# A change to a kernel

A Trainium2 kernel in raw Bass. Each change is traced through the code before it is run; then its result is given, and at the end why.

## The inputs

From the reference program:

~~~python
D_MODEL = 1024
BATCH = 1
SEQ = 1024
DEPTH = 1
DN_HEAD_DIM = 128
DN_WIDTH = D_MODEL // 2
DN_HEADS = DN_WIDTH // DN_HEAD_DIM
SHORT_CONV = 4
GLA_VAL_DIM = 128
GLA_WIDTH = D_MODEL - DN_WIDTH
GLA_HEADS = GLA_WIDTH // GLA_VAL_DIM
GLA_KEY_DIM = GLA_VAL_DIM // 2
GLA_GATE_RANK = 16
GLA_TAU = 16.0
MIX_WIDTH = DN_WIDTH + GLA_WIDTH
IN_SPLITS = (DN_WIDTH, DN_WIDTH, DN_WIDTH, DN_WIDTH, DN_HEADS, DN_HEADS,
             GLA_HEADS * GLA_KEY_DIM, GLA_HEADS * GLA_KEY_DIM, GLA_WIDTH, GLA_WIDTH, GLA_GATE_RANK)
IN_WIDTH = sum(IN_SPLITS)
CHUNK = 64
D_FF = 2816
FFN_CONV = 3
ALPHA = (2.0 * DEPTH) ** 0.25
BETA_INIT = (8.0 * DEPTH) ** -0.25
EPS = 1e-6
_first_inputs = first_inputs
_narrow_inputs = first_inputs
N_ATTN_HEADS = 8
HEAD_DIM = 64
ATTN_WIDTH = N_ATTN_HEADS * HEAD_DIM
N_RG_BLOCKS = 8
RG_WIDTH = 512
RG_BLOCK = RG_WIDTH // N_RG_BLOCKS
MIX_WIDTH_2 = ATTN_WIDTH + RG_WIDTH
IN_COLS = 3 * ATTN_WIDTH + 2 * RG_WIDTH
BAND_BLOCK = 64
CONV_WIDTH = 4
def setup_inputs(seed=0):
    out = dict(first_inputs(seed))
    for name, value in second_inputs(seed + 1).items():
        if name != "x":
            out[name + "_2"] = value
    return out
def setup_inputs(seed=0):
    import zlib
    import numpy as np
    out = dict(_drawn_inputs(seed))
    spreads = {}
    factors = {'norm_mix_g_2': 2.737,
     'conv_b_2': 3.43,
     'rg_a_b_2': 8.0,
     'rg_x_b_2': 8.0,
     'norm_cross_g_2': 8.0,
     'norm_mem_g_2': 8.0,
     'norm_mlp_g_2': 8.0}
    for name, (base, spread) in spreads.items():
        noise = np.random.default_rng([zlib.crc32(name.encode()), seed]).standard_normal(out[name].shape)
        drawn = base * np.exp(spread * noise) if base else spread * noise
        out[name] = __import__('jax').numpy.asarray(drawn.astype(out[name].dtype))
    for name, factor in factors.items():
        out[name] = (out[name] * factor).astype(out[name].dtype)
    return out
~~~

## The kernel

This version passes the check below. Parts that the changes do not touch are left out, as marked.

~~~python
import math
from contextlib import ExitStack
import concourse.bass as bass
from concourse import mybir
F32 = mybir.dt.float32
F32R = mybir.dt.float32r
I32 = mybir.dt.int32
ALU = mybir.AluOpType
ACT = mybir.ActivationFunctionType
AX = mybir.AxisListType.X
P = 128
BANK = 512
D = 1024
KD = D // P
T = 1024
# ... lines 16 to 20 left out
GLA_K = 64
# ... lines 22 to 25 left out
GC = 64
# ... lines 27 to 30 left out
HEADS, HD = 8, 64
RADIUS = 64
MEM = 256
PAIRS, CLASSES, WINDOW = HEADS // 2, 4, 256
# ... lines 35 to 56 left out
    def new(self, name, *key, step=1):
        sem = self.sem(name)
        self.total[name] += step
        assert (name, *key) not in self.seen, (name, *key)
        self.seen[(name, *key)] = key[0] + 1 if name.startswith("bank") else self.total[name]
        return sem, step
    def at(self, name, *key):
        if self.known is None:
            return self.sem(name), 1
        return self.sem(name), self.known[(name, *key)]
# ... lines 67 to 69 left out
    def wait_ge(self, name, *key):
        sem, value = self.signals.at(name, *key)
        if self.passed.get(name, 0) < value:
            self.passed[name] = value
            self.engine.wait_ge(sem, value)
    def new(self, name, *key, step=1):
        return self.signals.new(name, *key, step=step)
# ... lines 77 to 97 left out
def half(h):
    return slice(h * BANK, (h + 1) * BANK)
# ... lines 100 to 116 left out
def token_products(k, stage, w, c0, halves, n_k, n_tiles=NT, scale=None):
    for h in halves:
        for k0 in range(0, n_k, 2):
            rows = None if scale is None else (scale, h)
# ... lines 121 to 150 left out
    out, at = [], [-lag * n for n in range(len(steps))]
# ... lines 152 to 172 left out
    for delay, step in steps:
# ... lines 174 to 199 left out
def piece_steps(k, stage, w, c0, c, ring, after=(), halves=range(HALVES)):
# ... lines 201 to 220 left out
def schedule(k):
# ... lines 222 to 234 left out
        for delay, step in ada_steps(k, part, tuple(range(8))):
# ... lines 236 to 243 left out
    for step in turns:
# ... lines 245 to 276 left out
        for step in steps:
# ... lines 278 to 287 left out
    fill = []
# ... lines 289 to 294 left out
    fill, done = spaced(fill), 0
# ... lines 296 to 322 left out
    def rows(tiles):
        return [lambda n=n: k.unit("norm_scale_rows", 1, n) for n in tiles]
# ... lines 325 to 345 left out
    for step in late:
# ... lines 347 to 349 left out
    for step in f3:
        step()
    for step in rows((6, 7)):
# ... lines 353 to 355 left out
    k.unit("rows_add", 1, (6, 7))
    for n in range(2):
        up(0, n, first[n], 1)
    for i in range(NFF // 2):
# ... lines 360 to 368 left out
        ps = [k.panel("down", (i, h), rows_of(w_down, i * 2 * P, 2 * P, h * BANK, BANK), True, (1, h)) for h in range(2)]
# ... lines 370 to 381 left out
        for step in applies("norm_mem", (0, 1)):
# ... lines 383 to 385 left out
    for step in feats("norm_mem", (0, 1), tuple(range(8))):
# ... lines 387 to 394 left out
    def cv(k0):
        p = k.panel("cv", (0, k0), rows_of(d["w_cv_2"][0], k0 * P, 2 * P, 0, BANK), False)
# ... lines 397 to 409 left out
    for step in ln_a[:2]:
        step()
    ck(1)
    for step in ln_a[2:]:
# ... lines 414 to 417 left out
    k.unit("keep", 0)
    for step in ln_b[:2]:
        step()
    ck(3)
    for step in mix_a:
        step()
    for step in ln_b[2:]:
# ... lines 425 to 427 left out
    for step in mf_a:
# ... lines 429 to 432 left out
    k.unit("keep", 1)
    for step in mix_b:
# ... lines 435 to 438 left out
    for step in mf_b:
# ... lines 440 to 442 left out
    for i in range(4):
# ... lines 444 to 448 left out
        else:
            first = [k.panel("v", (0, k0), rows_of(w_in2, k0 * P, 2 * P, 1024, BANK), True) for k0 in range(0, KD, 2)]
# ... lines 451 to 461 left out
    for k0 in range(0, KD, 2):
        p = first[k0 // 2]
        k.unit("to_tokens", "v", 0, k0, KD, tuple(range(NT)), p, used=p, last=("v", 0, NT - 1) if k0 == KD - 2 else None)
    k.unit("masks_load")
# ... lines 466 to 477 stand in the diff
        k.unit("turn", t)
    def weigh(t):
        k.banks.take(("weigh", t), (6, 7))
        k.unit("weigh", t)
    def out_turn(b):
        for pair in (2 * (b // 2), 2 * (b // 2) + 1):
            for side in range(2):
                k.banks.take(("out_turn", pair, b % 2, side), (6, 7))
            k.unit("out_turn", b, pair, b % 2)
    for t in range(AHEAD):
        score(t)
    k.unit("weights", 0)
    for t in range(len(k.steps)):
        if t + AHEAD < len(k.steps):
            score(t + AHEAD)
# ... lines 493 to 505 left out
    made = [k.panel("w_out", (0, h, 0), rows_of(d["w_out_2"][0], 0, 2 * P, h * BANK, BANK), True) for h in range(2)]
    for c in range(4):
        k.unit("mix_split", c, 0)
# ... lines 509 to 516 left out
    for c in range(4, 8):
        k.unit("mix_split", c, 0)
    def last_split():
        out_turn(3)
        for c in (0, 1, 4, 5, 6, 7, 2, 3):
            k.unit("mix_split", c, 1)
# ... lines 523 to 545 left out
    made = [k.panel("w_co", (0, h, k0), rows_of(d["w_co_2"][0], k0 * P, 2 * P, h * BANK, BANK), True)
# ... lines 547 to 591 left out
    for i in range(NFF2 // 4):
# ... lines 593 to 604 left out
        for u in range(2):
            ps = [k.panel("mlp_out", (i, u, h), rows_of(w_mo, (i * 4 + u * 2) * P, 2 * P, h * BANK, BANK), True)
# ... lines 607 to 644 left out
def norm_features(k, s, tiles, ring, chunks):
# ... lines 646 to 649 left out
    k.unit("norm_features", s, tiles, chunks)
def memory(k, nc, stack):
    names = {}
    def place(name, shape, dt=F32, at=None):
        nonlocal top
        size = 4
        for n in shape[1:]:
            size *= n
        size = -(-size // 32) * 32
        if at is None:
            at, top = top, top + size
        names[name] = names.get(name, 0) + 1
        unique = name if names[name] == 1 else f"{name}_{names[name]}"
        assert at + size <= limit, (name, at, size)
        return nc.alloc_sbuf_tensor_at(unique, list(shape), dt, offset=at)
# ... lines 665 to 684 left out
    rows = top
# ... lines 686 to 690 left out
    k.ft, k.mixed = place("ft", [P, KD, T]), place("mixed", [P, 8, T])
    after_ft = start + 4 * KD * T
    k.v_feat, k.g_v = place("v_feat", [P, 4, T]), place("g_v", [P, NT, BANK])
    k.xhat0 = place("xhat_ln0", [P, NT, D], at=after_ft)
    k.x_in = place("x_in", [P, NT, D], at=after_ft + 4 * 8 * T)
# ... lines 696 to 698 left out
    k.pre = [place(f"conv_in{n}", [P, 3 + T]) for n in range(2)]
    top = second + 8 * D + 256
    k.g_qk, k.cum = place("g_qk", [P, 4, T]), place("cum", [P, 2, T])
    k.length = place("length", [P, T], at=top)
    k.cum_tmp = place("cum_tmp", [P, 2, BANK])
    k.rab, k.keep, k.w_g2 = place("rab", [RANK + 8, T]), place("keep", [P, BANK]), place("w_g2", [RANK, 2 * P])
# ... lines 705 to 709 left out
    k.z = place("z", [P, 4, T])
    k.state = place("state", [P, H4, P], at=rows)
    k.mod_part = place("mod_part", [P, BANK], at=rows + 4 * BANK * 3)
    k.mod_first = [place(f"mod_first{n}", [P, BANK], at=late + 4 * BANK * n) for n in range(4)]
    k.delta = []
    for u in range(2):
# ... lines 716 to 722 left out
        t.at, t.vtok = place(f"at{u}", [P, H4, P]), place(f"vtok{u}", [P, H4, P], at=rows + 4 * BANK * (1 + u))
# ... lines 724 to 729 left out
    k.ang, k.turns = place("ang", [P, BANK], at=early(0, 2048)), place("turns", [P, BANK], at=early(1, 0))
    k.cos_w, k.sin_w = place("cos_out", [P, BANK], at=early(2, 64)), place("sin_out", [P, BANK], at=early(2, 2048 + 64))
    k.masks_w = place("masks_out", [P, 5, WINDOW], at=early(3, 64))
    k.dist_i = place("dist_i", [P, 3, WINDOW], I32, at=early(4, 1024 + 64))
    k.dist, k.near = place("dist", [P, 3, WINDOW], at=early(5, 64)), place("near", [P, 3, WINDOW], at=early(6, 64))
    k.count, k.pos_i = place("count", [P, 2, WINDOW], at=early(6, 3072 + 64)), place("pos_i", [P, BANK], I32, at=early(7, 1024 + 64))
    k.resid = place("resid", [P, NT, D], at=limit - 4 * NT * D)
    whole, limit = limit, limit - 4 * NT * D
    def at(blocks, more=0):
        return start + 4 * D * blocks + more
    k.xhat = [place(f"xhat{n}", [P, D], at=at(25 + n, 256)) for n in range(4)]
    k.feat_part = [place(f"feat_part{n}", [P, BANK], at=at(29, 256 + 4 * BANK * n)) for n in range(2)]
    k.square = place("square", [P, D], at=late + 8 * D)
    k.gated = place("gated", [P, BANK], at=late + 8 * D)
    k.mod_last = place("mod_last", [P, BANK], at=late + 8 * D + 4 * BANK)
    k.ft2 = [place(f"ft_{n}", [P, KD, T], F32R, at=at(b)) for n, b in (("hi", 0), ("lo", 12))]
    k.ffn_hid = [[place(f"ffn_hid{n}_{x}", [P, T], F32R, at=at(8 + 2 * n + m)) for m, x in enumerate(("hi", "lo"))]
                 for n in range(2)]
    k.ffn_conv = [place(f"ffn_conv{n}", [P, T], at=at(20 + n)) for n in range(2)]
    k.ffn_in = [place(f"ffn_in{n}", [P, 3 + T], at=at(22 + n, 32 * n)) for n in range(2)]
# ... lines 750 to 752 left out
    k.ft4 = [k.ft2[0], place("ftx_lo", [P, KD, T], F32R, at=at(16))]
    k.mix2 = place("mix2", [P, 8, T], at=at(8))
    k.gates_w = place("gates_w", [P, 4, 4, P], at=rows)
    top = at(24)
    k.u_in = place("u_in", [P, 3 + T])
    top = at(25, 256)
    k.uc, k.h_f = place("uc", [P, T]), place("h_fwd", [P, T])
    k.ra = [place(f"gate_a{z}", [P, T]) for z in range(2)]
    k.ri, k.th, k.a_ = ([place(f"{n}{z}", [P, T]) for z in range(2)] for n in ("gate_x", "th", "a_coef"))
    k.wrapped = [place(f"wrapped_{x}", [P, KD, P], F32R) for x in ("hi", "lo")]
    k.cos, k.sin = place("cos", [P, T], at=rows), place("sin", [P, T], at=rows + 4 * T)
    k.t_cos, k.t_sin = (place(n, [P, BANK], at=late + 8 * D + 4 * BANK * j) for j, n in enumerate(("t_cos", "t_sin")))
    top = at(24)
    k.v_near = place("v_near", [P, NT, HEADS, HD + 1])
    k.v_class = place("v_class", [P, CLASSES, 2, HEADS, HD + 1])
# ... lines 768 to 773 stand in the diff
    k.row_stat = [place(f"row_stat{n}", [P, 2, 8, 2, 4], at=at(7, 512 * n)) for n in range(2)]
    k.least, k.weight = place("least", [P, 8, 4], at=at(7, 1024)), place("weight", [P, 8, 4], at=at(7, 1152))
    k.factor, k.part = place("factor", [P, 2, 8, 4], at=at(7, 1280)), place("part", [P, 2, 8, 4], at=at(7, 1536))
    k.mix_hi, k.mix_lo = place("mix_hi", [P, 8, T], F32R, at=at(30, 512)), place("mix_lo", [P, 8, T], F32R, at=at(8))
    k.high_more = [place(f"panel_more{n}", [P, D], F32R, at=x) for n, x in enumerate((at(24), at(29, 256)))]
    k.ft5, k.c_q = [k.ft2[0], k.mix_lo], place("c_q", [P, CROSS, T], at=at(30, 512))
    k.k_mem, k.v_mem = place("k_mem", [P, CROSS, MEM], at=late), place("v_mem", [P, MEM // P, BANK], at=late + 4 * D)
# ... lines 781 to 783 left out
    k.p_tc = [place(f"p_tc{n}", [P, MEM // P, BANK]) for n in range(2)]
    k.mix_co = [place(f"mix_co_{x}", [P, CROSS, T], F32R, at=at(4 * n)) for n, x in enumerate(("hi", "lo"))]
    k.high_co = [place(f"panel_co{n}", [P, D], F32R, at=at(8 + n)) for n in range(CROSS)]
    k.ft3 = [place(f"ftm_{n}", [P, KD, T], F32R, at=at(b)) for n, b in (("hi", 0), ("lo", 30))]
    k.mlp_hid = [[place(f"mlp_hid{n}_{x}", [P, T], F32R, at=at((8, 10, 24, 26)[n] + m)) for m, x in enumerate(("hi", "lo"))]
                 for n in range(4)]
    k.high3 = [place(f"panelm_hi{n}", [P, D], F32R, at=at(12 + n)) for n in range(SPLITS)]
    k.mlp_act = [place(f"mlp_act{n}", [P, BANK], at=late + 4 * BANK * n) for n in range(2)]
    k.mlp_sq = [place(f"mlp_square{n}", [P, BANK], at=late + 4 * BANK * (2 + n)) for n in range(2)]
    k.bank = [stack.enter_context(nc.psum_tensor(f"bank{n}", [P, BANK], F32)) for n in range(8)]
class Shared(Kernel):
    def __init__(self, nc, dram, known, stack):
        self.nc, self.dram, self.stack = nc, dram, stack
        self.signals, self.banks = Signals(nc, stack, known), Banks()
# ... lines 798 to 809 left out
        for name in VECTORS:
            rows, at, n, done = flat_rows(dram[name]), self.first_col[name], dram[name].size() // P, 0
            while done < n:
                t, row = divmod(at + done, P)
                take = min(n - done, P - row)
                self.loads.append((t, row, take, rows[done:done + take, :]))
# ... lines 816 to 845 left out
    def unit(self, name, *args, used=None, last=None):
        if used is not None:
            self.release[used] = last
            self.last_use[used] = len(self.order)
        self.order.append((name, args, used))
    def passed(self, p, index, high=False):
        before = self.high_before[p] if high else self.slot_before[p]
# ... lines 853 to 860 left out
        before = (part, 0) if n else {GT_A: None, SH_F: (GT_A, 1), SC_F: (SH_F, 1)}[part]
# ... lines 862 to 876 left out
class Program(Lane):
# ... lines 878 to 882 left out
    def filled(self, *key):
        b, n = self.k.banks.uses[key]
        return f"bank{b}_filled", n
# ... lines 886 to 924 left out
    def run(self, steps):
        for index, (name, args, used) in enumerate(self.k.order):
            self.before(index, used)
            if name in steps:
                steps[name](*args)
def others(name):
    return [n for n in ("PE", "DVE", "ACT", "POOL", "SP") if n != name]
def tensor_program(k):
    te = k.nc.tensor
# ... lines 934 to 939 left out
    def fill(ins, *key):
        ins.then_inc(*pe.new(*pe.filled(*key)))
    def barrier(n):
        te.drain().then_inc(*pe.new("PE_phase", n))
        for name in others("PE"):
            pe.wait_ge(f"{name}_phase", n)
    def vectors():
        pe.wait_ge("constants", "ident")
# ... lines 948 to 951 left out
    def ada(i, n, k2, p):
# ... lines 953 to 956 left out
        for kk in range(2):
            c = 2 * k2 + kk
            rows = slice(c % 4 * 32, c % 4 * 32 + 32)
# ... lines 960 to 975 left out
    def norm_features(s, tiles, chunks):
# ... lines 977 to 1077 left out
    def delta(n, s):
# ... lines 1079 to 1087 left out
        elif s == "scores":
            pe.wait_ge("conv_silu", 11, 1)
            pe.wait_ge("unit_length", 7)
# ... lines 1091 to 1136 left out
        elif s == "out":
# ... lines 1138 to 1140 left out
            for h in range(H4):
                te.matmul(ps[:, tile(h)], k.state[:, h, :], t.q[:, h, :], start=True, stop=False)
                m = te.matmul(ps[:, tile(h)], t.vnew[:, h, :], t.at[:, h, :], start=False, stop=True)
# ... lines 1144 to 1146 left out
        elif s == "norm":
            pe.wait_ge("delta_act", n, "square")
            ps = free("delta", n, "rms")
            fill(te.matmul(ps[:], k.ones[:], words(t.sq), start=True, stop=True), "delta", n, "rms")
    def length(c):
        for h in range(HALVES):
            pe.wait_ge("length_squares", c, h)
            ps = free("length", c, h)
            fill(te.matmul(ps[:], k.ones[:], k.length[:, half(h)], start=True, stop=True), "length", c, h)
    def gla_gates(h):
        pe.wait_ge("gate2_loaded")
        pe.wait_ge(*pe.evicted("rab", h))
        for c in range(2):
            ps = free("gate2", c, h)
            fill(te.matmul(ps[:], k.w_g2[:, c * P:(c + 1) * P], k.rab[0:RANK, half(h)], start=True, stop=True),
                 "gate2", c, h)
    def gla(n, s):
        if s == "scores":
# ... lines 1165 to 1167 left out
            for h in range(4):
                m = te.matmul(ps[:, tile(h)], k.k_inv[:, h, :], k.g_qk[:, h // 2, tile(n)], start=True, stop=True)
# ... lines 1170 to 1172 left out
            for pr in range(2):
                m = te.transpose(ps[:, tile(pr)], k.kd[:, pr, :], k.ident[:])
            fill(m, "gla", n, "kt")
        elif s == "values":
# ... lines 1177 to 1179 left out
            for h in range(4):
                m = te.matmul(ps[:, tile(h)], k.g_v[:, n, tile(h)], k.at_g[:, h, :], start=(h == 0), stop=False)
            pe.wait_ge(*pe.evicted("gla", n, "kt"))
            banks = [free("gla", n, f"add{c}") for c in range(2)]
            for pr in range(2):
                for c in range(2):
                    rows, cols = slice(c * GC, (c + 1) * GC), slice(pr * 2 * P, (pr + 1) * 2 * P)
                    m = te.matmul(banks[c][:, cols], k.kd_tok[rows, pr, :], k.g_v[rows, n, cols], start=True, stop=True)
                    if pr:
                        fill(m, "gla", n, f"add{c}")
        elif s.startswith("state"):
# ... lines 1191 to 1196 left out
            for h in range(4):
                m = te.matmul(ps[:, h * P + c * GC:h * P + (c + 1) * GC], k.st_g[:, h, :],
# ... lines 1199 to 1204 left out
        elif s == "norm":
            pe.wait_ge("gla_act", n, "square")
            ps = free("gla", n, "rms")
            fill(te.matmul(ps[:], k.ones[:], words(k.sq_g), start=True, stop=True), "gla", n, "rms")
# ... lines 1209 to 1239 left out
    def rglru(i):
        pe.wait_ge("gates_loaded", 7)
        pe.wait_ge("rglru_dve", i, "uc")
        for z in range(2):
            for ty in range(2):
                for h in range(HALVES):
                    ps = free("rg_gate", i, z, ty, h)
                    fill(te.matmul(ps[:], k.gates_w[:, i, ty * 2 + z, :], k.uc[:, half(h)], start=True, stop=True),
                         "rg_gate", i, z, ty, h)
    def score(t):
        b, pair, hf, j = k.steps[t]
        n = 4 * hf + j
        pe.wait_ge("rope_sum", "rk", pair, 1)
        first = n * P - HD
        near = [(first, 0, WINDOW)]
        if n == 0:
            near = [(T - HD, 0, HD), (0, HD, WINDOW - HD)]
        elif n == NT - 1:
            near = [(first, 0, WINDOW - HD), (0, WINDOW - HD, HD)]
        banks = [free("score", t, hb) for hb in range(2)]
        heads = [slice(hb * HD, (hb + 1) * HD) for hb in range(2)]
        for k0, c0, count in near:
# ... lines 1262 to 1270 stand in the diff
            ps = free("turn", t, hb)
            for kk in range(4):
                m = te.transpose(ps[:, tile(kk)], k.scores[(2 * t + hb) % len(k.scores)][:, tile(kk)], k.ident[:])
            fill(m, "turn", t, hb)
    def weigh(t):
        b, pair, hf, j = k.steps[t]
        n = 4 * hf + j
# ... lines 1278 to 1281 left out
        for hb in range(2):
            pe.wait_ge(*pe.evicted("turn", t, hb))
            for side in range(2):
                for c in range(2):
                    v = k.v_class[:, j, c, 2 * pair + hb, :] if side else k.v_near[:, (n + c) % NT, 2 * pair + hb, :]
                    at = (2 * side + hb) * (HD + 1)
                    m = te.matmul(ps[:, at:at + HD + 1], k.p_t[(2 * t + hb) % 4][:, 2 * side + c, :], v,
                                  start=(hb == side == c == 0), stop=(hb == side == c == 1))
        fill(m, "weigh", t)
    def out_turn(b, pair, hf):
        pe.wait_ge("scaled_out", b)
        heads = slice(pair % 2 * 2, pair % 2 * 2 + 2)
        for side in range(2):
            ps = free("out_turn", pair, hf, side)
            for j in range(4):
                m = te.transpose(ps[:, tile(j)], words(k.heads_out[b % 2][:, side, j, heads, :]), k.ident[:])
            fill(m, "out_turn", pair, hf, side)
    def ck(c, p):
# ... lines 1300 to 1302 left out
        for kk in range(KD):
            m = te.matmul(ps[:, 0:MEM], w[0][:, kk, :], k.mem_ft[:, kk, :], start=(kk == 0), stop=(kk == KD - 1))
        fill(m, "ck", c)
    def c_score(i, u, head, n):
# ... lines 1307 to 1309 left out
        fill(te.matmul(ps[:, 0:MEM], k.c_q[:, head, tile(n)], k.k_mem[:, head, :], start=True, stop=True),
             "c_score", i, u)
    def c_turn(i, u):
        pe.wait_ge("c_weights_done", i, u)
        ps = free("c_turn", i, u)
        for kk in range(2):
            m = te.transpose(ps[:, tile(kk)], k.c_scores[u % len(k.c_scores)][:, tile(kk)], k.ident[:])
        fill(m, "c_turn", i, u)
    def c_weigh(i, u0, head, hf):
# ... lines 1319 to 1323 left out
        for kk in range(2):
            m = te.matmul(ps[:], k.v_mem[:, kk, tile(head)], k.p_tc[hf][:, kk, :], start=(kk == 0), stop=(kk == 1))
# ... lines 1326 to 1342 left out
    pe.run(dict(down_row=down_row, length=length, barrier=barrier, vectors=vectors, ada=ada, ada_turn=ada_turn, rab=rab, piece=piece,
                norm_features=norm_features, project=project,
                to_tokens=to_tokens, decay_gates=decay_gates, delta=delta, gla_gates=gla_gates, gla=gla, up=up,
                down=down, rg_in=rg_in, rglru=rglru, score=score, turn=turn, weigh=weigh, out_turn=out_turn, ck=ck,
                c_score=c_score,
                c_turn=c_turn, c_weigh=c_weigh, mlp_in=mlp_in, mlp_out=mlp_out))
def vector_program(k):
# ... lines 1350 to 1353 left out
    mixed_before = dict(zip(mixed[1:], mixed))
# ... lines 1355 to 1362 left out
        if used is None or used not in lowered:
# ... lines 1364 to 1369 left out
    v.before = before
    def evict(ins, *key):
        ins.then_inc(*v.new(*v.evicted(*key)))
    def barrier(n):
# ... lines 1374 to 1376 left out
    def constants():
# ... lines 1378 to 1385 left out
    def vectors():
        for n in range(k.n_vt):
            v.wait_ge(*v.filled("vectors", n))
            count = min(P, k.n_rows - n * P)
            evict(dve.tensor_copy(k.cols[:, n * P:n * P + count], v.bank("vectors", n)[:, 0:count]), "vectors", n)
# ... lines 1391 to 1437 left out
        x, y, step = k.newton[:, 0, cols], k.rstd[:, cols], k.newton[:, 1, cols]
# ... lines 1439 to 1447 left out
            did(dve.scalar_tensor_tensor(y, step, 1.5, y, ALU.add, ALU.mult), *(("step", n) if n < 3 else (4,)))
# ... lines 1449 to 1451 left out
    def ln0_resid(n):
# ... lines 1453 to 1469 left out
    def norm_scale_rows(s, n):
# ... lines 1471 to 1474 left out
    def norm_features(s, tiles, chunks):
# ... lines 1476 to 1509 left out
    def final(n, n0):
        x = k.resid2[:, n, :]
# ... lines 1512 to 1519 left out
    def project(stage, c, h, p):
        ps = v.bank(stage, c, h)
        if stage in ("rq", "rk"):
            hs = half(h)
            if h:
                v.wait_ge("rope_sum", stage, c, 0)
            elif c or stage == "rk":
                v.wait_ge("rope_sum", *((stage, c - 1, 1) if c else ("rq", 3, 1)))
# ... lines 1528 to 1534 left out
    def piece_out(stage, c, h):
# ... lines 1536 to 1543 left out
        dve.tensor_scalar(out, pre[:, h * BANK:(h + 1) * BANK], k.taps[:, c, 0:1], None, ALU.mult).then_inc(
            *v.new("conv_tap", c, h, 0))
        for j in range(1, 4):
            v.wait_ge("conv_tap", c, h, j - 1)
            dve.scalar_tensor_tensor(out, pre[:, j + h * BANK:j + (h + 1) * BANK], k.taps[:, c, j:j + 1], out, ALU.mult,
# ... lines 1549 to 1562 left out
    def to_tokens(stage, h, k0, n_k, tiles, p):
# ... lines 1564 to 1570 left out
        for n in tiles:
# ... lines 1572 to 1585 left out
                if n == 0:
                    v.wait_ge("rglru_dve", 3, "out")
                    dve.memset(k.v_near[:, :, :, HD:HD + 1], 1.0)
                m = dve.tensor_copy(k.v_near[:, n, :, 0:HD], ps[:].rearrange("p (h d) -> p h d", h=HEADS))
# ... lines 1590 to 1596 stand in the diff
    def softplus(name, x, out, ready, *key):
        v.wait_ge(*ready)
        dve.tensor_scalar(out, x, 0.0, None, ALU.max).then_inc(*v.new(f"{name}_softplus", *key, "max"))
        v.wait_ge(f"{name}_softplus", *key, "max")
# ... lines 1601 to 1716 left out
    def unit_length(c):
        v.wait_ge("length_root", c)
        x = k.mixed[:, c, :]
        dve.tensor_tensor(x, x, k.length[:], ALU.mult).then_inc(*v.new("unit_length", c))
    def gla_gates(h):
        if h == 0:
            dve.memset(k.keep[:], 1.0).then_inc(*v.new("gla_keep", "ones"))
            v.wait_ge("gla_keep", "ones")
            dve.memset(k.keep[:].rearrange("p (n t) -> p n t", t=GC)[:, :, 0], 0.0).then_inc(*v.new("gla_keep", "all"))
# ... lines 1726 to 1741 left out
    def gla(n, s):
# ... lines 1743 to 1761 left out
        elif s.startswith("state"):
# ... lines 1763 to 1774 left out
            for h in range(4):
                rows = slice((h % 2) * GLA_K, (h % 2 + 1) * GLA_K)
# ... lines 1777 to 1820 left out
    def rg_params():
# ... lines 1822 to 1832 left out
        dve.memset(k.u_in[:, 2 + T:3 + T], 0.0).then_inc(*v.new("rg_dve", "params"))
    def rg_in(i, g, h, p):
# ... lines 1835 to 1845 left out
        dve.tensor_scalar(k.uc[:], k.u_in[:, 0:T], par[:, 0:1], par[:, 4:5], ALU.mult, ALU.add).then_inc(
# ... lines 1847 to 1910 left out
        for rows in (slice(0, 32), slice(64, 96)):
            m = dve.tensor_scalar(k.sin_w[rows, :], k.sin_w[rows, :], -1.0, None, ALU.mult)
        did(m, "sign")
    def masks():
        done("cos", 7)
        v.wait_ge("constants", "distances")
# ... lines 1917 to 1939 left out
    def score(t):
        b, pair, hf, j = k.steps[t]
# ... lines 1942 to 1946 left out
        for hb in range(2):
# ... lines 1948 to 1950 left out
            v.wait_ge(*v.filled("score", t, hb))
# ... lines 1952 to 1954 left out
        for hb in range(2):
            s = k.scores[(2 * t + hb) % len(k.scores)]
            v.wait_ge(*v.evicted("score", t, hb))
            dve.tensor_reduce(own[:, :, j, pair % 2 * 2 + hb], s[:].rearrange("p (s c) -> p s c", s=2), AX,
                              ALU.min).then_inc(*v.new("score_least", t, hb))
    def weigh(t):
        b, pair, hf, j = k.steps[t]
        heads = slice(pair % 2 * 2, pair % 2 * 2 + 2)
        total = k.row_stat[b % 2][:, 0, :, 1, :].rearrange("p (s j) h -> p s j h", s=2)
        if b > 1:
            for before in (2 * (b // 2) - 2, 2 * (b // 2) - 1):
                v.wait_ge(*v.filled("out_turn", before, hf, 1))
# ... lines 1967 to 1970 left out
    def mix_split(c, h):
# ... lines 1972 to 1995 left out
    def out_turn(b, pair, hf):
        v.wait_ge(*v.filled("out_turn", pair, hf, 1))
        v.wait_ge(*v.evicted("out_turn", pair, hf, 0))
# ... lines 1999 to 2009 left out
    def c_turn(i, u):
        hf = u // 4 % 2
# ... lines 2012 to 2040 left out
    v.run(dict(mix_split=mix_split, down_row=down_row, norm_scale_rows=norm_scale_rows, unit_length=unit_length, barrier=barrier, constants=constants, vectors=vectors, ada_turn=ada_turn, piece_out=piece_out, ln0_norm=ln0_norm,
               ln0_resid=ln0_resid, gla_start=gla_start, z_gate=z_gate, gg_gate=gg_gate,
               modulation=modulation, norm_rows=norm_rows, moments=moments, deviation=deviation, norm_apply=norm_apply,
               norm_features=norm_features, final=final, project=project, to_tokens=to_tokens, decay_gates=decay_gates,
# ... lines 2045 to 2048 left out
def scalar_program(k):
# ... lines 2050 to 2069 left out
    def mix_split(c, h):
        last = len(k.steps) - 1
        a.wait_ge(*a.evicted("score", last, 1))
# ... lines 2073 to 2076 left out
        else:
            a.wait_ge("rglru_dve", c - PAIRS, "out")
        act.activation(k.mix_hi[:, HIGH_PLACE[c], half(h)], k.mix2[:, c, half(h)], ACT.Copy).then_inc(
# ... lines 2080 to 2089 left out
    a.before = before
    def evict(ins, *key):
        ins.then_inc(*a.new(*a.evicted(*key)))
    def barrier(n):
# ... lines 2094 to 2096 left out
    def vectors():
# ... lines 2098 to 2102 left out
    def condition():
        for n in range(k.n_vt):
            a.wait_ge(*a.evicted("vectors", n))
        act.activation(k.cond[:], k.col("c", 0, KD), ACT.Silu).then_inc(*a.new("condition_silu"))
    def norm_features(s, tiles, chunks):
# ... lines 2108 to 2147 left out
    def keep(g):
        a.wait_ge("rows_done", 2, 4 * g + 3)
        act.dma_start(k.dram["spill"][half(g), :].rearrange("(n p) d -> p n d", p=P), k.resid[:, 4 * g:4 * g + 4, :]
                      ).then_inc(*a.new("kept%d" % g, step=16))
# ... lines 2152 to 2163 left out
    def ada_out(i, n):
        dst, before = k.quadrants(i, n)
# ... lines 2166 to 2169 left out
    def conv_silu(c, h):
        a.wait_ge("conv_tap", c, h, 3)
        x = (k.mixed[:, c, :] if c < 8 else k.v_feat[:, c - 8, :])[:, half(h)]
        act.activation(x, x, ACT.Silu).then_inc(*a.new("conv_silu", c, h))
# ... lines 2174 to 2204 left out
    def unit_length(c):
# ... lines 2206 to 2213 left out
    def delta(n, s):
# ... lines 2215 to 2217 left out
        if s == "decay":
# ... lines 2219 to 2221 left out
            evict(act.copy(words(t.g_row), a.bank("delta", n, "g_row")[:]), "delta", n, "g_row")
# ... lines 2223 to 2230 left out
        elif s == "scores":
# ... lines 2232 to 2234 left out
            evict(act.copy(words(t.vtok), a.bank("delta", n, "vt")[:]), "delta", n, "vt")
        elif s == "begin":
            a.wait_ge("delta_dve", n, "qd")
            a.wait_ge(*a.filled("delta", n, "kt"))
            evict(act.copy(words(t.ktok), a.bank("delta", n, "kt")[:]), "delta", n, "kt")
        elif s.startswith("left"):
# ... lines 2241 to 2243 left out
            evict(act.copy(blocks(t.prod, int(s[4:]), 0), ps.rearrange("p (h n c) -> p h n c", h=H4, c=1 << int(s[4:]))),
                  "delta", n, s)
        elif s == "solve":
            a.wait_ge(*a.filled("delta", n, "vn"))
            evict(act.copy(words(t.vnew), a.bank("delta", n, "vn")[:]), "delta", n, "vn")
# ... lines 2249 to 2258 left out
    def gla(n, s):
# ... lines 2260 to 2272 left out
        elif s == "scores":
# ... lines 2274 to 2277 left out
            m = act.copy(words(k.kd_tok), a.bank("gla", n, "kt")[:, 0:2 * P])
# ... lines 2279 to 2289 left out
    def up(c, g, h, p):
# ... lines 2291 to 2294 left out
        evict(act.activation(k.ffn_in[g][:, 3 + h * BANK:3 + (h + 1) * BANK], a.bank("up", c, g, h)[:], ACT.Copy),
# ... lines 2296 to 2308 left out
    def rg_in(i, g, h, p):
        a.wait_ge(*a.filled("rg", i, g, h))
        if g == 0:
# ... lines 2312 to 2314 left out
            evict(act.copy(k.u_in[:, 2 + h * BANK:2 + (h + 1) * BANK], a.bank("rg", i, g, h)[:]), "rg", i, g, h)
        else:
            evict(act.activation(k.mix2[:, i + 4, half(h)], a.bank("rg", i, g, h)[:], ACT.Gelu_apprx_tanh),
                  "rg", i, g, h)
    def rglru(i):
# ... lines 2320 to 2322 left out
        else:
            for g in range(2):
                a.wait_ge("kept%d" % g)
# ... lines 2326 to 2337 left out
        for z in range(2):
            a.wait_ge("rglru_dve", i, "square", z)
            act.activation(k.th[z][:], k.th[z][:], ACT.Sqrt).then_inc(*a.new("rglru_act", i, "root", z))
    def masks():
# ... lines 2342 to 2347 stand in the diff
        for hb in range(2):
            s, h = k.scores[(2 * t + hb) % len(k.scores)], pair % 2 * 2 + hb
            a.wait_ge("score_least", t, hb)
            for side in range(2):
                m = act.activation(s[:, side * WINDOW:(side + 1) * WINDOW], s[:, side * WINDOW:(side + 1) * WINDOW],
                                   ACT.Exp, bias=own[:, side, j, h:h + 1], scale=-1.0)
            m.then_inc(*a.new("weights_done", t, hb))
    def turn(t):
        for hb in range(2):
# ... lines 2357 to 2359 left out
            evict(act.copy(words(k.p_t[(2 * t + hb) % 4]), a.bank("turn", t, hb)[:]), "turn", t, hb)
# ... lines 2361 to 2363 left out
    def out_turn(b, pair, hf):
        a.wait_ge(*a.filled("out_turn", pair, hf, 0))
        evict(act.copy(k.mix2[:, pair, half(hf)], a.bank("out_turn", pair, hf, 0)[:]), "out_turn", pair, hf, 0)
    def ck(c, p):
        a.wait_ge(*a.filled("ck", c))
        evict(act.copy(k.k_mem[:, c, :], a.bank("ck", c)[:, 0:MEM]), "ck", c)
# ... lines 2370 to 2381 left out
    def c_weigh(i, u0, head, hf):
        a.wait_ge(*a.filled("c_weigh", i, u0))
        act.activation(k.mix_co[0][:, head, half(hf)], a.bank("c_weigh", i, u0)[:], ACT.Copy).then_inc(*a.new("co_hi", i, u0))
    def mlp_in(i, c, h, p):
        if i or c:
            a.wait_ge("mlp_square", *((i, c - 1, h) if c else (i - 1, 3, h)))
        a.wait_ge(*a.filled("mlp_in", i, c, h))
        evict(act.activation(k.mlp_act[h][:], a.bank("mlp_in", i, c, h)[:], ACT.Relu), "mlp_in", i, c, h)
        if i:
# ... lines 2391 to 2397 stand in the diff
               merge=merge, out_turn=out_turn, ck=ck, c_score=c_score, c_finish=c_finish, c_weigh=c_weigh, mlp_in=mlp_in))
def same_group(k, p, q):
    return k.panel_list[p][0] == k.panel_list[q][0] == "w_co" or \
        k.panel_list[p][0][:3] == "mlp" and k.panel_list[q][0][:3] == "mlp" or \
# ... lines 2402 to 2404 left out
def gpsimd_program(k):
# ... lines 2406 to 2421 left out
        if used is None or used not in worked:
# ... lines 2423 to 2432 left out
    g.before = before
    def barrier(n):
# ... lines 2435 to 2437 left out
    def constants():
        pool.memset(k.ones[:], 1.0).then_inc(*g.new("constants", "ones"))
        g.wait_ge("constants", "ones")
        pool.affine_select(out=k.ident[:], in_=k.ones[:], compare_op=ALU.is_equal, fill=0.0, base=0, pattern=[[-1, P]],
                           channel_multiplier=1).then_inc(*g.new("constants", "ident"))
        pool.affine_select(out=k.upper[:], in_=k.ones[:], compare_op=ALU.is_ge, fill=0.0, base=0, pattern=[[1, P]],
                           channel_multiplier=-1).then_inc(*g.new("constants", "upper"))
        pool.memset(k.masks[:], 0.0).then_inc(*g.new("constants", "masks"))
        g.wait_ge("constants", "masks")
        for lv in range(7):
# ... lines 2448 to 2450 left out
            pool.affine_select(out=view, in_=ones_v, compare_op=ALU.is_ge, fill=0.0, base=0,
                               pattern=[[-2 * s, P // (2 * s)], [0, s]], channel_multiplier=1).then_inc(
                                   *g.new("constants", "from", lv))
            g.wait_ge("constants", "from", lv)
            pool.affine_select(out=view, in_=view, compare_op=ALU.is_ge, fill=0.0, base=s - 1,
                               pattern=[[2 * s, P // (2 * s)], [0, s]], channel_multiplier=-1).then_inc(
                                   *g.new("constants", "mask", lv))
        g.wait_ge("constants", "upper")
        pool.tensor_copy(k.chunk_mask[:], k.upper[:]).then_inc(*g.new("constants", "upper_copy"))
        g.wait_ge("constants", "upper_copy")
        pool.memset(k.chunk_mask[0:GC, GC:P], 0.0).then_inc(*g.new("constants", "all"))
        pool.iota(k.dist_i[:, 0, :], pattern=[[1, WINDOW]], base=-HD, channel_multiplier=-1)
        pool.iota(k.dist_i[:, 1:3, :], pattern=[[-P, 2], [1, WINDOW]], base=0, channel_multiplier=-1).then_inc(
            *g.new("constants", "distances"))
    def ln0_resid(n):
# ... lines 2466 to 2468 left out
    def norm_scale_rows(s, n):
        if n < 6:
            rows_add(s, (n,))
    def rows_add(s, tiles):
# ... lines 2473 to 2476 left out
    def norm_features(s, tiles, chunks):
# ... lines 2478 to 2485 left out
                                       *g.new("ft_lo1", s, tiles[0], j))
    def project(stage, c, h, p):
        if stage in ("rq", "rk"):
            g.wait_ge(*g.evicted(stage, c, h))
# ... lines 2490 to 2495 stand in the diff
            lv = int(s[4:])
            if lv == 1:
                g.wait_ge("delta_dve", n, "inv_t")
                g.wait_ge(*g.filled("delta", n, "lt"))
# ... lines 2500 to 2503 left out
    def conv_silu(c, h):
        if c > 7:
            return
        if c:
            g.wait_ge("unit_length", c - 1)
        g.wait_ge("gla_sum", 1)
        g.wait_ge("conv_silu", c, h)
# ... lines 2511 to 2517 left out
    def gla(n, s):
        if s == "prep":
# ... lines 2520 to 2524 left out
            for hb in range(2):
                rows = slice(hb * GLA_K, (hb + 1) * GLA_K)
                m = pool.tensor_tensor(k.k_inv[rows].rearrange("p (a b) t -> p a b t", b=2)[:, :, hb, :],
                                       k.g_qk[rows, 2:4, tile(n)], k.e_up[rows], ALU.mult)
# ... lines 2529 to 2550 left out
    def wrap():
        g.features_ready("norm_mix", NT)
        for x, w in zip(k.ft4, k.wrapped):
            pool.tensor_copy(w[:, :, 0:HD], x[:, :, T - HD:T])
            m = pool.tensor_copy(w[:, :, HD:P], x[:, :, 0:HD])
        m.then_inc(*g.new("wrapped"))
    def merged(b):
        g.wait_ge("merge_dve", b, "weight")
        weight = k.weight[:].rearrange("p (s j) h -> p s (j h)", s=2)
        out = k.heads_out[b % 2][:].rearrange("p s j h d -> p s (j h) d")
        for side in range(2):
            for n in range(2):
                rows = slice(8 * n, 8 * n + 8)
# ... lines 2564 to 2570 stand in the diff
def sync_program(k):
    sync = k.nc.sync
    sp = Program(k, sync)
    d = k.dram
# ... lines 2575 to 2587 left out
    sp.before = before
    def barrier(n):
# ... lines 2590 to 2595 left out
    def norm_rows(s):
# ... lines 2597 to 2602 left out
        elif s == "norm_final":
            sp.wait_ge(*sp.filled("out_turn", PAIRS - 1, 1, 1))
# ... lines 2605 to 2616 left out
    def ln0_resid(n):
# ... lines 2618 to 2620 left out
        sync.dma_start(k.dram["spill"][n * P:(n + 1) * P, :], k.x_in[:, n, :]).then_inc(
            *sp.new("spilled%d" % (n % 3), n, step=16))
    def resid_load():
# ... lines 2624 to 2627 left out
        sync.dma_start(k.resid[:], d["spill"].rearrange("(n p) d -> p n d", p=P)).then_inc(
# ... lines 2629 to 2660 left out
    def angles_load():
        sp.wait_ge(*sp.filled("rg_gate", 3, 1, 1, 1))
        n = 0
        for x, rows in ((k.cos, slice(0, 64)), (k.sin, slice(64, 128))):
            for at in (0, 64):
# ... lines 2666 to 2677 stand in the diff
        sync.dma_start(words(k.near_masks), d["mask_spill"]).then_inc(*sp.new("masks_loaded", step=16))
    def classes():
        for n in range(NT):
            sp.wait_ge(*sp.evicted("v", 0, n))
        n = 0
        for r in range(CLASSES):
# ... lines 2684 to 2691 left out
    def exchange(b):
# ... lines 2693 to 2697 left out
        near, by_class = (d["stat_spill"][b % 2, side] for side in range(2))
        sync.dma_start(near.rearrange("(j p) c -> p j c", p=P), own[:, 0]).then_inc(*sp.new("stats_out0", b, step=16))
        sync.dma_start(by_class.rearrange("(p r) c -> p r c", p=P), own[:, 1]).then_inc(
            *sp.new("stats_out1", b, step=16))
        sp.wait_ge("stats_out1", b)
        sync.dma_start(other[:, 0], by_class.rearrange("(j p) c -> p j c", p=P)).then_inc(
# ... lines 2704 to 2711 left out
    def final(n, n0):
# ... lines 2713 to 2715 left out
        sync.dma_start(d["out"][0, n * P:(n + 1) * P, :], k.resid2[:, n, :]).then_inc(
            *sp.new("out_stored%d" % (n % 2), n, step=16))
    sp.run(dict(tables_store=tables_store, barrier=barrier, x_load=x_load, rab_load=rab_load, norm_rows=norm_rows, ln0_resid=ln0_resid,
                resid_load=resid_load, gate_rows=gate_rows, decay_gates=decay_gates, gates=gates, resid_back=resid_back, positions=positions,
# ... lines 2720 to 2735 left out
def kernel(**inputs):
# ... lines 2737 to 2741 left out
    def declare(nc):
        dram = {name[3:]: nc.dram_tensor(name, a.shape, mybir.dt.from_np(a.dtype), kind="ExternalInput").ap()
                for name, a in arrays.items()}
        dram["out"] = nc.dram_tensor("out", (1, T, D), F32, kind="ExternalOutput").ap()
        dram["mask_spill"] = nc.dram_tensor("mask_spill", (P, 5 * WINDOW), F32, kind="Internal").ap()
        dram["stat_spill"] = nc.dram_tensor("stat_spill", (2, 2, BANK, 8), F32, kind="Internal").ap()
        dram["angle_spill"] = nc.dram_tensor("angle_spill", (P, T), F32, kind="Internal").ap()
        dram["spill"] = nc.dram_tensor("spill", (T, D), F32, kind="Internal").ap()
# ... lines 2750 to 2758 left out
~~~

## The check

Each version is built for the chip and then run in the instruction-level simulator with its race detector on. The run must end, and the outputs must be finite and agree with the reference within bounds. A version can fail by a data race, a semaphore race, a deadlock, NaN or inf, wrong values, a read of memory that it has not written, or a refusal by the build. The simulator fills memory that was never written with NaN and refuses most reads of bytes that still belong to an earlier tile. The race detector takes semaphore waits and drains, with what follows from them, as order. Queue order serves between TensorE's matmuls and transposes, except in the row-tile case below; on another engine it does not order a compute instruction's write after an earlier compute instruction's read, whatever the distance. It also counts as data races, when nothing orders them, two engines on one PSUM bank and 32-partition quadrant, reads included; two matmuls from different row tiles of one tiling mode into one bank and quadrant; and two Pool instructions in which different Q7 cores both read or both write the same 16 partitions, the cores being counted from each operand's start partition. A wait on an engine's compute instruction covers its earlier compute instructions. Most reads of SBUF or PSUM bytes last written under another tensor's name are refused, padding included.

## Change 1, to the kernel above

~~~diff
--- before.py
+++ after.py
@@ -466,12 +466,14 @@
     k.unit("classes")
     projections(k, "rq", w_in2, 0, 512, True)
     projections(k, "rk", w_in2, 512, 512, True)
-    k.unit("resid_back")
+    k.unit("by_class")
     k.steps = [(b, 2 * (b // 2) + s // 4, b % 2, s % 4) for b in range(4) for s in range(8)]
     def score(t):
         for hb in range(2):
             k.banks.take(("score", t, hb), (0, 1, 2, 3))
         k.unit("score", t)
+        if t % 16 == 15:
+            k.unit("resid_back", t // 16)
     def turn(t):
         for hb in range(2):
             k.banks.take(("turn", t, hb), (4, 5))
@@ -768,6 +770,7 @@
     k.k_feat = place("k_feat", [P, PAIRS, T])
     k.near_masks = place("near_masks", [P, 5, WINDOW])
     k.resid2 = place("resid2", [P, NT, D], at=at(16))
+    k.by_class = place("by_class", [P, PAIRS, 2, T], at=at(16))
     k.scores = [place(f"scores{n}", [P, BANK], at=at(n // 2, 2048 * (n % 2))) for n in range(2 * AHEAD + 2)]
     k.p_t = [place(f"p_t{n}", [P, 4, P], at=at(3 + n // 2, 2048 * (n % 2))) for n in range(4)]
     k.heads_out = [place(f"heads_out{n}", [P, 2, 4, 4, HD], at=x) for n, x in enumerate((at(5), rows))]
@@ -1262,9 +1265,11 @@
             for hb, rows in enumerate(heads):
                 te.matmul(banks[hb][:, c0:c0 + count], k.mix2[rows, pair, tile(n)],
                           k.k_feat[rows, pair, k0:k0 + count], start=True, stop=True)
+        pe.wait_ge("first_by_class" if pair == 0 else "by_class", pair, 1)
         for hb, rows in enumerate(heads):
-            fill(te.matmul(banks[hb][:, WINDOW:2 * WINDOW], k.mix2[rows, pair, half(hf)][:, j::CLASSES],
-                           k.k_feat[rows, pair, j::CLASSES], start=True, stop=True), "score", t, hb)
+            fill(te.matmul(banks[hb][:, WINDOW:2 * WINDOW],
+                           k.by_class[rows, pair, 0, half(hf)][:, j * P:(j + 1) * P],
+                           k.by_class[rows, pair, 1, j * WINDOW:(j + 1) * WINDOW], start=True, stop=True), "score", t, hb)
     def turn(t):
         for hb in range(2):
             pe.wait_ge("weights_done", t, hb)
@@ -1590,7 +1595,7 @@
             elif stage == "cv":
                 m = dve.tensor_copy(k.v_mem[:, n, :], ps[:])
             else:
-                v.wait_ge("resid_back")
+                v.wait_ge(f"resid_back{n // 4}")
                 r = k.resid2[:, n, half(h)]
                 m = dve.tensor_tensor(r, r, ps[:], ALU.add)
             evict(m, stage, h, n)
@@ -2342,6 +2347,13 @@
         for name, x in (("sign", k.sin_w), ("cos", k.cos_w)):
             a.wait_ge("tables", *((name, 7) if name == "cos" else (name,)))
             act.activation(x[:], x[:], ACT.Sin).then_inc(*a.new("tables_act", name))
+    def by_class():
+        a.wait_ge(*a.filled("rk", 3, 1))
+        a.wait_ge("rope_sum", "rk", 0, 1)
+        act.copy(k.by_class[:, 0, 0, :].rearrange("p (h r x) -> p h r x", h=2, r=CLASSES),
+                 k.mix2[:, 0, :].rearrange("p (h x r) -> p h r x", h=2, r=CLASSES))
+        act.copy(k.by_class[:, 0, 1, :].rearrange("p (r x) -> p r x", r=CLASSES),
+                 k.k_feat[:, 0, :].rearrange("p (x r) -> p r x", r=CLASSES)).then_inc(*a.new("first_by_class", 0, 1))
     def weights(t):
         b, pair, hf, j = k.steps[t]
         own = k.row_stat[b % 2][:, 0, :, 0, :].rearrange("p (s j) h -> p s j h", s=2)
@@ -2391,7 +2403,7 @@
             a.wait_ge(*a.filled("mlp_out", i - 1, c // 2, 1, NT - 1))
         a.wait_ge("mlp_square", i, c, h)
         act.activation(k.mlp_hid[c][0][:, half(h)], k.mlp_sq[h][:], ACT.Copy).then_inc(*a.new("mlp_hi", i, c, h))
-    a.run(dict(mix_split=mix_split, keep=keep, unit_length=unit_length, barrier=barrier, vectors=vectors, condition=condition, ada_out=ada_out, conv_silu=conv_silu,
+    a.run(dict(by_class=by_class, mix_split=mix_split, keep=keep, unit_length=unit_length, barrier=barrier, vectors=vectors, condition=condition, ada_out=ada_out, conv_silu=conv_silu,
                piece_out=piece_out, z_gate=z_gate, gg_gate=gg_gate, rab=rab, squares=squares,
                norm_apply=norm_apply, norm_features=norm_features, project=project, decay_gates=decay_gates, delta=delta, gla_gates=gla_gates, gla=gla,
                up=up, rg_params=rg_params, rg_in=rg_in, rglru=rglru, masks=masks, weights=weights, turn=turn,
@@ -2490,6 +2502,15 @@
             dst = k.mix2 if stage == "rq" else k.k_feat
             pool.tensor_tensor(dst[:, c, half(h)], k.t_cos[:], k.t_sin[:], ALU.add).then_inc(
                 *g.new("rope_sum", stage, c, h))
+    def by_class():
+        g.wait_ge(*g.filled("rk", 3, 1))
+        for pair in range(1, PAIRS):
+            g.wait_ge("rope_sum", "rk", pair, 1)
+            pool.tensor_copy(k.by_class[:, pair, 0, :].rearrange("p (h r x) -> p h r x", h=2, r=CLASSES),
+                             k.mix2[:, pair, :].rearrange("p (h x r) -> p h r x", h=2, r=CLASSES))
+            pool.tensor_copy(k.by_class[:, pair, 1, :].rearrange("p (r x) -> p r x", r=CLASSES),
+                             k.k_feat[:, pair, :].rearrange("p (x r) -> p r x", r=CLASSES)).then_inc(
+                                 *g.new("by_class", pair, 1))
     def delta(n, s):
         t = k.delta[n % 2]
         if s.startswith("left"):
@@ -2564,7 +2585,7 @@
                 m = pool.tensor_tensor(out[:, side, rows, :], out[:, side, rows, :],
                                        spread(weight[:, side, rows], 2, HD), ALU.mult)
         m.then_inc(*g.new("scaled_out", b))
-    g.run(dict(norm_scale_rows=norm_scale_rows, rows_add=rows_add, conv_silu=conv_silu, barrier=barrier, constants=constants, ln0_resid=ln0_resid, norm_features=norm_features,
+    g.run(dict(by_class=by_class, norm_scale_rows=norm_scale_rows, rows_add=rows_add, conv_silu=conv_silu, barrier=barrier, constants=constants, ln0_resid=ln0_resid, norm_features=norm_features,
                project=project,
                delta=delta, gla_start=gla_start, gla=gla, up=up, gates=gates, rglru=rglru, wrap=wrap,
                merged=merged))
@@ -2666,12 +2687,14 @@
                 sync.dma_start(x[at:at + 64, :], d["angle_spill"][rows, :]).then_inc(
                     *sp.new("angles_loaded", n, step=16))
                 n += 1
-    def resid_back():
-        for g in range(2):
-            sp.wait_ge("kept%d" % g)
-        sp.wait_ge(*sp.filled("rk", 3, 1))
-        sync.dma_start(k.resid2[:], d["spill"].rearrange("(n p) d -> p n d", p=P)).then_inc(
-            *sp.new("resid_back", step=16))
+    def resid_back(g):
+        for n in range(2):
+            sp.wait_ge("kept%d" % n)
+        for hb in range(2):
+            sp.wait_ge(*sp.filled("score", 16 * g + 15, hb))
+        sync.dma_start(k.resid2[:, 4 * g:4 * g + 4, :],
+                       d["spill"][g * BANK:(g + 1) * BANK, :].rearrange("(n p) d -> p n d", p=P)).then_inc(
+            *sp.new(f"resid_back{g}", step=16))
     def masks_load():
         sp.wait_ge("rglru_dve", 3, "out")
         sp.wait_ge(*sp.filled("v", 0, NT - 1))
~~~

### Trace

1. The hunks, in order.
- Schedule: `resid_back` before the scores becomes `by_class`, and `resid_back` with `t // 16` follows `score(15)` and `score(31)`.
- Memory: `k.by_class` `[P, PAIRS, 2, T]` goes at `at(16)`, where `resid2` lies.
- PE `score`: a new wait, and the class matmuls read `by_class`.
- DVE `to_tokens`: the wait becomes `resid_back{n // 4}`.
- ACT: new `by_class` copies pair 0 and signals `first_by_class`.
- ACT dictionary: one entry.
- Pool: new `by_class` copies pairs 1 to 3 and signals `by_class`. Its dictionary gains one entry.
- SP: `resid_back(g)` moves half the residual after two score waits.

2. Space. `by_class` takes 4 × 2 × 1024 × 4 = 32768 bytes per partition, which is blocks 16 to 23. `resid2` takes 8 × 1024 × 4 = 32768, the same range. `mix2` at `at(8)` ends at block 16 and `v_near` starts at block 24. `top` is not moved, because `at=` is given. The sum does not grow.

3. Who held blocks 16 to 23 before? `ftx_lo` at `at(16)` has the same 32 KiB and feeds the projections. ACT and Pool both wait on `filled("rk", 3, 1)` before their first write. The Trainium skill (TensorE) states that matmuls complete in program order, so every projection read is over by then. Can the Pool reads of `wrap` race the ACT write? ACT also waits on Pool's `("rope_sum", "rk", 0, 1)`, issued long after `wrap`, and a wait covers that engine's earlier instructions. For Pool's own write after that read, its waits on `rope_sum` give the order, not the queue. The old `kept` waits concern `k.resid`, at the top of the space, and DRAM `spill`. They are absent from the copies but remain in `resid_back`.

4. Do the copies see finished rope data? `rope_sum` counts rq 0,0 to 3,1 as 1 to 8 and rk 0,0 as 9, rk 0,1 as 10. ACT waits for 10, so all of `mix2` chunks 0 to 3 and both halves of `k_feat` chunk 0 are covered. Pool waits for 12, 14 and 16 for pairs 1, 2 and 3. Both halves of each key chunk are in.

5. Layout of the queries. Destination index h·512 + r·128 + x takes source h·512 + 4x + r. PE reads `half(hf)` and then `j * P:(j + 1) * P`. At hf=0, j=0, element 5 is source 20, and the old `j::CLASSES` gave 20. At hf=1, j=3, element 127 is 512 + 508 + 3 = 1023, also the old value. At hf=1, j=1, element 2 is 512 + 8 + 1 = 521, again equal.

6. Layout of the keys. Destination r·256 + x takes source 4x + r. PE reads `j * WINDOW:(j + 1) * WINDOW`. At j=0, element 0 is source 0; at j=2, element 100 is 402; at j=3, element 255 is 1023. The old slice names the same elements. Both operands use the same 64 `rows`, giving 64×128 and 64×256, and each output is 256 fp32 columns in the second half of its bank. Banks and row tiles per head are unchanged.

7. Are the operands legal? The copies use partition plus at most three free dimensions, all fp32 in SBUF, starting at partition 0. Pool touches no PSUM, and each Q7 core keeps its native 16 partitions for source and destination. The ACT copies likewise stay in SBUF. Nothing here asks for a partition step in a later dimension.

8. Signals for the first read. Pair 0 waits on `("first_by_class", 0, 1)`, which ACT makes once with value 1. Pairs 1, 2 and 3 wait on `by_class` values 1, 2 and 3, all from Pool in order. The query copy has no increment of its own, but the key copy after it on the same engine has, and the wait covers it. One engine increments each name, so no foreign increment can meet a wait. `name.startswith("bank")` is false for the new names.

9. Could `mix2` be overwritten while a copy reads it? `out_turn(b)` writes `mix2[:, pair, half(hf)]`, for b=0 pairs 0 and 1. Its writers wait on PE's `filled("out_turn", ...)`. PE reached those transposes after the scores of t=0 to 7, which waited for pair 0's copy at t=0 and pair 1's at t=4. For b=2, pairs 2 and 3 were awaited at t=16 and t=20. The later `mix_hi` write over `k_feat` follows the last score's eviction, hence pair 3's copy too. Closed.

10. When is a half of `by_class` overwritten? `resid2[:, 0:4, :]` covers blocks 16 to 19, and pairs 0 and 1 take 2 × 8192 bytes there, blocks 16 to 19. With `pair = 2 * (b // 2) + s // 4`, t=0 to 15 use pairs 0 and 1, and t=16 to 31 use pairs 2 and 3. Half 0 waits for both banks of `score(15)`. Pairs 2 and 3, in blocks 20 to 23, may still be being copied or read then, and the half 0 DMA does not touch them. Half 1 waits for both heads of t=31. The writes by ACT and Pool are ordered before those fills through PE's waits.

11. Can SP in `resid_back` block the work it waits for? The scores buffers at blocks 0 to 2 before `p_t` at block 3 admit 2·AHEAD + 2 = 6, so AHEAD is at most 2. `score(15)` then stands in trip t=13 for AHEAD 2, and its unit precedes `resid_back` 0. All engines run the one `order` list, and every new wait names a unit earlier in it: `filled("rk", 3, 1)`, `rope_sum`, the copies, then the score fills. The exchange placement is left out, but an exchange after this unit cannot be a prerequisite of the earlier `score(15)` under that ordering. The same holds for t=31.

12. Residual data. DMA g reads `spill[g * BANK:(g + 1) * BANK]`, rows 0 to 511 and 512 to 1023, as four tiles each. Both `kept` waits precede it. DVE at n=0 to 3 waits on `resid_back0` and at n=4 to 7 on `resid_back1`; each name gets one increment of 16 in a semaphore of its own. The Trainium skill on DMA says the full 16 means that all data landed, and there is no sharing of in-flight counts. The bytes DVE reads were last written as `resid2`. Any hidden waiter on the old name is not printed.

13. Weighing. No fault follows from the printed lines. The riskiest new access is the DMA over pairs 0 and 1 while later pairs are live. It is closed by `sp.wait_ge(*sp.filled("score", 16 * g + 15, hb))` together with the equal block boundaries at 20. What remains is the unseen semaphore total, which grows by three names. The forecast is that this version passes.

Verdict before the run: it passes the check (chance of passing: 88 in 100).

### Result

The version passed the check. It also gave the right result on a Trainium2 chip.

## Why change 1 passed

A near version failed with a data race:

~~~text
RaceCondition: Single-core race (core 0)
READ(k_feat_203) without proper synchronization with prior op WRITE(k_feat_203) which is Pool instruction #350, but this READ is only synchronized with Pool instructions through #349.
Prior Instruction I-23255 :  PL TensorTensor wait:S[bank6_evicted]>=82 out=[dt.float32@k_feat_203_set+3584:[[4096, 128], [1, 512]]] in=[dt.float32@t_cos_199_set:[[512, 128], [1, 512]], dt.float32@t_sin_200_set:[[512, 128], [1, 512]]] op=AluOpType.add  update:S[rope_sum]++1
Current Instruction I-23262 :  PL TensorCopy out=[dt.float32@by_class_206_set+7168:[[8192, 128], [1, 1024]]] in=[dt.float32@k_feat_203_set+3072:[[4096, 128], [1, 4], [4, 256]]]  update:S[by_class]++1
~~~

From that version to this one:

~~~diff
--- before.py
+++ after.py
@@ -2506,4 +2506,5 @@
         g.wait_ge(*g.filled("rk", 3, 1))
         for pair in range(1, PAIRS):
+            g.wait_ge("rope_sum", "rk", pair, 1)
             pool.tensor_copy(k.by_class[:, pair, 0, :].rearrange("p (h r x) -> p h r x", h=2, r=CLASSES),
                              k.mix2[:, pair, :].rearrange("p (h x r) -> p h r x", h=2, r=CLASSES))
~~~

`by_class` on Pool reads `k_feat` straight after Pool writes it, so it could most easily have broken at pair 3. `g.wait_ge(*g.filled("rk", 3, 1))` only shows that the matmuls are done. The rope add follows the eviction of that bank. The line `g.wait_ge("rope_sum", "rk", pair, 1)` waits for the add itself, with value 16 for pair 3.

The near version lacks only that line. Its message names the add writing at +3584, which is pair 3 half 1 (3 × 1024 + 512). It also names the key copy reading from +3072 into `by_class` at +7168 (3 × 2048 + 1024). The read was ordered through #349 and the write was #350.

Earlier adds were probably covered through DVE. Its rope step waits for `"rope_sum", stage, c, 0` or the previous chunk's half 1 before the eviction on which Pool waits. Nothing followed the last add.

The deciding rule is the checker's: queue order on Pool is not counted as order. Whether the chip would read stale keys is not run. Both operands start at partition 0, so each core reads its own partitions.

The trace in hindsight. The forecast was right. Step 4 decided it: it gives 12, 14 and 16 as the `rope_sum` values for pairs 1 to 3, and the near version fails where the 16 is missing. The values in steps 4 to 6, the AHEAD bound in step 11 and the block ranges recount correctly. Step 3 places `wrap` before the rope adds although its unit is not printed, and step 11 takes the `exchange` placement on ordering alone. The pass settles both for the checker, along with the unseen semaphore total and any hidden waiter on `resid_back`. Step 13 ranks the residual DMA as riskiest, while the only failure shown lies at step 4's wait.

To carry over. When a Pool copy is added that reads what earlier Pool instructions wrote, look for a wait on the last producer's own semaphore. A matmul-filled wait does not cover a later add, and earlier chunks may be ordered through another engine while the last one is not.
